# A change to a kernel

A Trainium2 kernel in raw Bass. Each change is traced through the code before it is run; then its result is given, and at the end why.

## The inputs

From the reference program:

~~~python
D_MODEL = 1024
BATCH = 1
SEQ = 1024
DEPTH = 1
HEAD_DIM = 64
RWKV_HEADS = 8
RWKV_WIDTH = RWKV_HEADS * HEAD_DIM
DECAY_LORA = 32
AAA_LORA = 32
ATTN_HEADS = 8
ATTN_WIDTH = ATTN_HEADS * HEAD_DIM
MIX_WIDTH = RWKV_WIDTH + ATTN_WIDTH
Q_RANK = 256
KV_RANK = 128
IDX_HEADS = 4
IDX_DIM = 64
TOPK_MAX = 256
Q_BLOCK = 128
NORM_EPS = 1e-6
LN_EPS = 1e-5
GN_EPS = 64e-5
SHIFT_SIZES = [RWKV_WIDTH, RWKV_WIDTH, RWKV_WIDTH, DECAY_LORA, AAA_LORA]
SHIFT_COLS = sum(SHIFT_SIZES)
IN_SIZES = [SHIFT_COLS, RWKV_WIDTH, Q_RANK, KV_RANK, IDX_DIM, IDX_HEADS, ATTN_WIDTH]
IN_COLS = sum(IN_SIZES)
SHIFT_SPLITS = np.cumsum(SHIFT_SIZES)[:-1].tolist()
IN_SPLITS = np.cumsum(IN_SIZES)[:-1].tolist()
DEPTH_2 = 2
MLA_HEADS = 4
QK_NOPE = 128
QK_ROPE = 64
V_HEAD = 128
Q_RANK_2 = 384
KV_RANK_2 = 256
ROPE_THETA = 10000.0
HG_HEADS = 4
HG_KEY = 128
HG_VAL = 128
HG_CHUNK = 64
MLA_WIDTH = MLA_HEADS * V_HEAD
HG_WIDTH = HG_HEADS * HG_VAL
HG_FDIM = HG_HEADS * HG_KEY
DENSE_FF = 2816
def setup_inputs(seed=0):
    out = dict(first_inputs(seed))
    for name, value in second_inputs(seed + 1).items():
        if name != "x":
            out[name + "_2"] = value
    return out
def setup_inputs(seed=0):
    import zlib
    import numpy as np
    out = dict(_drawn_inputs(seed))
    spreads = {}
    factors = {'k_k': 3.022,
     'kv_norm_g': 3.813,
     'kidx_g': 3.337,
     'kidx_b': 4.185,
     'q_a_norm_2': 4.445,
     'kv_a_norm_2': 3.872,
     'hg_lower_bounds_2': 6.107,
     'hg_out_norm_2': 4.143,
     'ffn_norm_2': 2.842}
    for name, (base, spread) in spreads.items():
        noise = np.random.default_rng([zlib.crc32(name.encode()), seed]).standard_normal(out[name].shape)
        drawn = base * np.exp(spread * noise) if base else spread * noise
        out[name] = __import__('jax').numpy.asarray(drawn.astype(out[name].dtype))
    for name, factor in factors.items():
        out[name] = (out[name] * factor).astype(out[name].dtype)
    return out
~~~

## The kernel

This version passes the check below. Parts that the changes do not touch are left out, as marked.

~~~python
import math
from contextlib import ExitStack
import numpy as np
import concourse.bass as bass
from concourse import mybir
F32 = mybir.dt.float32
F32R = mybir.dt.float32r
I32 = mybir.dt.int32
U32 = mybir.dt.uint32
ALU = mybir.AluOpType
ACT = mybir.ActivationFunctionType
AX = mybir.AxisListType.X
T = 1024
D = 1024
P = 128
NT = T // P
KD = D // P
HALF = 512
NEG = -1.0e30
TAKEN = -3.0e38
CH = 64
NCH = T // CH
LEVELS = 6
TOPK = 256
IDX_HEADS = 4
SLOTS = 256
NEXP = 8
# ... lines 28 to 30 left out
NPASS = (2 * T - NEXP) // ROOM + NEXP
# ... lines 32 to 51 left out
    def __init__(self, eng, sem, base=0):
        self.eng, self.sem, self.base, self.n = eng, sem, base, 0
# ... lines 54 to 60 left out
        self.ps = ctx.enter_context(nc.psum_tensor("ps", [P, 8, HALF], F32))
# ... lines 62 to 64 left out
    def settle(self, eng):
        eng.sem_inc(self.passed, 1)
    def c(self, name, p0=0, p1=P):
        o, w = CST[name]
        return self.cst[p0:p1, o:o + w]
    def v(self, name, j, p0=0, p1=P):
        o, _ = VEC[name]
        return self.vec[p0:p1, o + j:o + j + 1]
    def vs(self, name, p0=0, p1=P):
        o, w = VEC[name]
        return self.vec[p0:p1, o:o + w]
class Stage:
    def __init__(self, core, name):
        self.nc, self.name, self.stack, self.sems = core.nc, name, ExitStack(), []
    def sem(self, name):
        s = self.nc.alloc_semaphore(f"{self.name}_{name}")
        self.sems.append(s)
        return s
    def sb(self, name, shape, dt=F32):
        return self.stack.enter_context(self.nc.sbuf_tensor(f"{self.name}_{name}", shape, dt))
# ... lines 85 to 93 left out
def pairs(eng, count, body, first=0):
    lo, hi = first // 2, count // 2
    if hi - lo > 1:
        with eng.Fori(lo, hi, 1) as i:
            for u in range(2):
                body(2 * i + u, u, i)
    else:
        for i in range(lo, hi):
            for u in range(2):
                body(2 * i + u, u, i)
    if count % 2 and count > first:
        body(count - 1, 0, count // 2)
def load_constants(core):
    nc, d = core.nc, core.dram
    st = Stage(core, "const")
# ... lines 109 to 111 left out
        def _(sp):
            sp.dma_start(core.cst[:, :], d["constants"]).then_inc(loaded, 16)
            sp.dma_start(core.vec[:, :], d["vectors"]).then_inc(loaded, 16)
            sp.wait_ge(loaded, 32)
    st.end()
def norm_transpose(core, name, x, xT, gain, source, out=None, room=None, router=None, moves=()):
    nc = core.nc
    st = Stage(core, name)
# ... lines 120 to 128 left out
    gain_in, summed, mean, root, inverse = (st.sem(x) for x in ("gain_in", "summed", "mean", "root", "inverse"))
    scaled, turned, rounded, placed = (st.sem(x) for x in ("scaled", "turned", "rounded", "placed"))
# ... lines 131 to 228 left out
def gemm_t(core, name, weights, count, kb, xT, dest, first=0, func=ACT.Copy):
    nc = core.nc
    st = Stage(core, name)
# ... lines 232 to 236 left out
        def _(sp):
            def load(n, u):
                src = weights[first + n] if isinstance(n, int) else \
                    weights[bass.ds(n + first, 1)].rearrange("a p n -> p (a n)")
                sp.dma_start(w[:, u, :], src).then_inc(loaded[u], 16)
            for n in range(min(2, count)):
                load(n, n)
            def ahead(n, u, i):
                sp.wait_ge(product, n - 1)
                load(n, u)
            pairs(sp, count, ahead, first=2)
        @block.tensor
        def _(pe):
            def one(n, u, i):
                pe.wait_ge(loaded[u], (i + 1) * 16)
                pe.wait_ge(psum_free, n + 1)
                for k in range(kb):
                    for h in range(2):
                        last = nc.tensor.matmul(core.ps[:, 2 * u + h, :], w[:, u, k * P:(k + 1) * P],
                                                xT[:, k, h * HALF:(h + 1) * HALF], start=(k == 0), stop=(k == kb - 1))
                last.then_inc(product, 1)
            pairs(pe, count, one)
        @block.scalar
        def _(act):
            act.sem_inc(psum_free, 2)
            def one(n, u, i):
                act.wait_ge(product, n + 1)
                nc.scalar.activation(dest(n), core.ps[:, 2 * u:2 * u + 2, :].rearrange("p a n -> p (a n)"),
                                     func).then_inc(psum_free, 1)
            pairs(act, count, one)
# ... lines 267 to 269 left out
    st = Stage(core, name)
    raw = st.sb("raw", [P, 2, KD * P])
# ... lines 272 to 277 left out
    rounded, split, product, psum_free = (st.sem(x) for x in ("rounded", "split", "product", "psum_free"))
# ... lines 279 to 293 left out
        def _(sp):
            def load(n, u):
                src = weights[n] if isinstance(n, int) else weights[bass.ds(n, 1)].rearrange("a p n -> p (a n)")
                sp.dma_start(raw[:, u, :], src).then_inc(loaded[u], 16)
            for n in range(min(2, total)):
                load(n, n)
            def ahead(n, u, i):
                sp.wait_ge(split, n - 1)
                load(n, u)
            pairs(sp, total, ahead, first=2)
# ... lines 304 to 345 left out
        def _(dve):
            def split_block(n, u):
                dve.wait_ge(rounded, n + 1)
                nc.vector.tensor_tensor(low[:, u, :], raw[:, u, :], high[:, u, :].bitcast(F32), ALU.subtract).then_inc(split, 1)
            pairs(dve, total, lambda n, u, i: split_block(n, u))
# ... lines 351 to 353 left out
    st = Stage(core, "operands")
# ... lines 355 to 367 left out
     bounded, inverse, spreaded, turned, unit, products, heads, removed, decayed, grown) = (
        st.sem(x) for x in ("loaded", "zeroed", "ones", "scaled", "step", "own_scaled", "own_step", "keyed", "squared", "lowrank", "lora",
                            "gates", "scanned", "eased", "keys", "lengths", "rooted", "bounded", "inverse", "spread", "turned", "unit",
                            "products", "heads", "removed", "decayed", "grown"))
    with nc.Block("operands") as block:
        @block.sync
        def _(sp):
            sp.dma_start(up[:, 0, :], d["w_up"]).then_inc(loaded, 16)
            sp.dma_start(up[:, 1, :], d["a_up"]).then_inc(loaded, 16)
            sp.wait_ge(loaded, 32)
        @block.gpsimd
        def _(pool):
            nc.gpsimd.memset(bonus[:, :, 0:1], 0.0).then_inc(zeroed, 1)
            for j in range(4):
                pool.wait_ge(eased, j + 1)
                pool.wait_ge(unit, j + 1)
                nc.gpsimd.tensor_tensor(A[:, j, :], A[:, j, :], KK[:, j, :], ALU.mult).then_inc(removed, 1)
# ... lines 385 to 541 left out
    st = Stage(core, "chunks")
# ... lines 543 to 558 left out
    q_ready, q_copied, upd_ready, updated = ([st.sem(f"{x}{g}") for g in range(2)] for x in ("q_ready", "q_copied", "upd_ready", "updated"))
    ps = core.ps
# ... lines 561 to 581 left out
        def _(sp):
            for to, source in moves:
                sp.dma_start(to, source).then_inc(fetched_beside, 16)
            sp.wait_ge(fetched_beside, 16 * len(moves))
# ... lines 586 to 612 left out
            def mm(out, weights, moving, start, stop):
                for h in halves:
                    last = nc.tensor.matmul(out[h], weights[h], moving[h], start=start, stop=stop)
                return last
# ... lines 617 to 841 left out
    st = Stage(core, "rwkv_out")
# ... lines 843 to 852 left out
        st.sem(x) for x in ("loaded", "sums", "centred", "squared", "counted", "meanvar", "rooted", "inverse", "spread", "turned",
                            "scaled", "added", "up", "up_done", "latent_made", "latent_done", "absorbed", "absorb_done"))
    with nc.Block("rwkv_out") as block:
        @block.sync
        def _(sp):
            sp.dma_start(down[:, :, :], d["spill_down"][:, 0:2, :]).then_inc(loaded, 16)
            for n in range(4):
                sp.dma_start(w_uq[:, n, :], d["w_uq"][n]).then_inc(loaded, 16)
            sp.dma_start(latent_T, d["spill_down"][:, 2, :]).then_inc(loaded, 16)
            sp.dma_start(w_uk[:, :, :], d["w_uk"]).then_inc(loaded, 16)
            sp.dma_start(w_uv[:, :, :], d["w_uv"]).then_inc(loaded, 16)
            sp.wait_ge(loaded, 16 * 8)
# ... lines 865 to 978 left out
    st = Stage(core, name)
# ... lines 980 to 983 left out
    mean_ready, centred_done, squared, sums, meansq, rooted, inverse, spreaded, turned, d_link = (
        st.sem(x) for x in ("mean_ready", "centred", "squared", "sums", "meansq", "rooted", "inverse", "spread", "turned", "d_link"))
# ... lines 986 to 1016 left out
        def _(act):
            for i, g in enumerate(groups):
                if g[4]:
                    act.wait_ge(centred_done, 1)
                for b in g[0]:
                    nc.scalar.activation(sq[:, b, :], x[:, b, :], ACT.Square).then_inc(squared, 1)
            for i, g in enumerate(groups):
                act.wait_ge(meansq, i + 1)
                nc.scalar.activation(stat[:, 1, i, :], stat[:, 0, i, :], ACT.Sqrt).then_inc(rooted, 1)
                act.wait_ge(inverse, i + 1)
                nc.scalar.activation(spread[i], stat[:, 2, i, :].unsqueeze(2).to_broadcast([P, NT, P]), ACT.Copy).then_inc(spreaded, 1)
# ... lines 1028 to 1061 left out
    st = Stage(core, name)
    turned, free = st.sem("turned"), st.sem("free")
# ... lines 1064 to 1066 left out
        def _(pe):
            for n, g in enumerate(groups):
                if n >= 2:
                    pe.wait_ge(free, n - 1)
                for m, (_, src) in enumerate(g):
                    last = nc.tensor.transpose(core.ps[:, n % 2, m * P:(m + 1) * P], src, core.c("eye"))
                last.then_inc(turned, 1)
        @block.scalar
        def _(act):
            for n, g in enumerate(groups):
                act.wait_ge(turned, n + 1)
                for m, (dst, _) in enumerate(g):
                    last = nc.scalar.activation(dst, core.ps[:, n % 2, m * P:m * P + dst.shape[1]], ACT.Copy)
                last.then_inc(free, 1)
# ... lines 1081 to 1087 left out
    st = Stage(core, name)
    raw = st.sb("raw", [P, 2, KD * P])
# ... lines 1090 to 1094 left out
    rounded, split, product, psum_free = (st.sem(x) for x in ("rounded", "split", "product", "psum_free"))
# ... lines 1096 to 1120 left out
        def _(sp):
            for n in range(N):
                if n >= 2:
                    sp.wait_ge(split, n - 1)
                sp.dma_start(raw[:, n % 2, :], weights[first + n]).then_inc(loaded[n % 2], 16)
# ... lines 1126 to 1194 left out
        def _(pool):
            for n in range(N):
                u = n % 2
                pool.wait_ge(rounded, n + 1)
                if n >= 2:
                    pool.wait_ge(product, n - 1)
                if n >= 1 and spread(n) > spread(n - 1) + 1:
                    pool.wait_ge(compared, WIDE * (spread(n - 1) + 2))
                nc.gpsimd.tensor_tensor(low[:, u, :], raw[:, u, :], high[:, u, :].bitcast(F32), ALU.subtract).then_inc(split, 1)
# ... lines 1204 to 1274 left out
def attention(core, name, heads, scores, values, masks, scale, outT, fill=False, moves=()):
    nc = core.nc
    st = Stage(core, name)
    masked_s = st.sb("masked", [P, 2, T])
# ... lines 1279 to 1290 left out
            def _(sp):
                for to, source in moves:
                    sp.dma_start(to, source).then_inc(moved, 16)
                sp.wait_ge(moved, 16 * len(moves))
        if fill:
            blank = st.sb("blank", [P, D])
            blanked, filled = st.sem("blanked"), st.sem("filled")
            @block.gpsimd
            def _(pool):
                nc.gpsimd.memset(blank[:, :], 0.0).then_inc(blanked, 1)
            @block.sync
            def _(sp):
                sp.wait_ge(blanked, 1)
                for j in range(NPASS):
                    sp.dma_start(core.dram["y_slot"][j * ROOM:(j + 1) * ROOM, :].rearrange("(b p) n -> p b n", b=3),
                                 blank[0:ROOM // 3, :].unsqueeze(1).to_broadcast([ROOM // 3, 3, D])).then_inc(filled, 16)
                sp.wait_ge(filled, 16 * NPASS)
# ... lines 1308 to 1384 left out
def pair_products(core, name, dst, units, gate=None, scale=1.0, rows=P):
    nc = core.nc
    st = Stage(core, name)
# ... lines 1388 to 1390 left out
        def _(pe):
            for n, parts in enumerate(units):
                if n >= 4:
                    pe.wait_ge(free, n - 3)
                for h in range(2):
                    for m, (w, x) in enumerate(parts):
                        last = nc.tensor.matmul(core.ps[0:rows, 2 * (n % 4) + h, :], w, x[:, h * HALF:(h + 1) * HALF],
                                                start=(m == 0), stop=(m == len(parts) - 1))
                last.then_inc(product, 1)
# ... lines 1400 to 1403 left out
            def _(act):
                for n in range(len(units)):
                    act.wait_ge(product, n + 1)
                    nc.scalar.activation(dst(n), ps(n), ACT.Copy, scale=scale).then_inc(free, 1)
        else:
            @block.vector
            def _(dve):
                for n in range(len(units)):
                    dve.wait_ge(product, n + 1)
                    nc.vector.tensor_tensor(dst(n), ps(n), gate(n), ALU.mult).then_inc(free, 1)
# ... lines 1414 to 1416 left out
    st = Stage(core, name)
# ... lines 1418 to 1420 left out
        def _(sp):
            for dst, src in moves:
                sp.dma_start(dst, src).then_inc(loaded, 16)
            sp.wait_ge(loaded, 16 * len(moves))
    st.end()
def product_and_norm(core, name, xT, weights, source, gain_row, normed, out=None, router=False):
    nc = core.nc
    st = Stage(core, name)
# ... lines 1429 to 1431 left out
    raw = st.sb("raw", [P, 2, HALF])
# ... lines 1433 to 1439 left out
    rows = None if out is None else st.sb("rows", [P, 2, D])
# ... lines 1441 to 1444 left out
    router_in, turned, copied, scored = (st.sem(n) for n in ("router_in", "turned", "copied", "scored"))
# ... lines 1446 to 1448 left out
    (xin, gain_in, rounded, split, used, product, added, summed, eased, mean, root, inverse, scaled, written) = (
        st.sem(n) for n in ("xin", "gain_in", "rounded", "split", "used", "product", "added", "summed", "eased", "mean", "root",
                            "inverse", "scaled", "written"))
# ... lines 1452 to 1594 left out
def lift_and_norm(core, name, w_q, w_k, w_v, down, queries, keys, values, key_rope, table, oT, gain, gated, sq):
    nc = core.nc
    st = Stage(core, name)
    units = [(w_k[n], (3, 4)) for n in range(4)] + [(w_q[n], (0, 1, 2)) for n in range(8)]
    U = len(units)
    raw = st.sb("raw", [P, 2, 3 * P])
# ... lines 1601 to 1616 left out
     v_made, v_placed, squared, sums, gated_done, meansq, rooted, inverse, spreaded, turned, normed) = (
        st.sem(x) for x in ("loaded_v", "rounded", "split", "x_rounded", "x_split", "product", "freed_a", "freed_d", "key_scaled",
                            "key_made", "key_placed", "v_rounded", "v_split", "v_made", "v_placed", "squared", "sums", "gated",
                            "meansq", "rooted", "inverse", "spread", "turned", "normed"))
    with nc.Block(name) as block:
        @block.sync
        def _(sp):
            for n in range(U):
                if n >= 2:
                    sp.wait_ge(split, n - 1)
                sp.dma_start(raw[:, n % 2, 0:size(n)], units[n][0]).then_inc(loaded[n % 2], 16)
                if n == 3:
                    sp.dma_start(raw_v[:, :, :], w_v.rearrange("(k p) n -> p k n", p=P)).then_inc(loaded_v, 16)
# ... lines 1630 to 1725 left out
        def _(dve):
            tt = nc.vector.tensor_tensor
            def split_unit(n):
                dve.wait_ge(rounded, n + 1)
                part = (slice(None), n % 2, slice(0, size(n)))
# ... lines 1731 to 1763 left out
def projections_and_norms(core, name, weights, xT, segments, down, room, z, gains, table=None):
    nc = core.nc
    st = Stage(core, name)
    raw = room[:, 0:2, :]
# ... lines 1768 to 1777 left out
    rounded, split, product, psum_free = (st.sem(x) for x in ("rounded", "split", "product", "psum_free"))
    angles, d_link, reduced, sines = (st.sem(x) for x in ("angles", "d_link", "reduced", "sines"))
    squared, pooled, sums, meansq, rooted, inverse, spreaded, turned = (
        st.sem(x) for x in ("squared", "pooled", "sums", "meansq", "rooted", "inverse", "spread", "turned"))
# ... lines 1782 to 1792 left out
    with nc.Block(name) as block:
        @block.sync
        def _(sp):
# ... lines 1796 to 1802 left out
            def ahead(n, u, i):
                sp.wait_ge(split, n - 1)
                load(n, u)
            pairs(sp, total, ahead, first=2)
        @block.tensor
        def _(pe):
# ... lines 1809 to 1819 left out
            def behind(s):
# ... lines 1821 to 1835 left out
        def _(act):
# ... lines 1837 to 1849 left out
            def behind(s):
# ... lines 1851 to 1869 left out
        def _(dve):
# ... lines 1871 to 1890 left out
            first = segments[0][0] + 2
            summed = segments[0][0] + segments[1][0] + 2
# ... lines 1893 to 1923 left out
def inputs_and_gates(core, name, l, xT, weights, inputs, qk, z, small):
    nc = core.nc
    st = Stage(core, name)
    raw = st.sb("raw", [P, 2, HALF])
# ... lines 1928 to 1932 left out
    rounded, split, used, product = (st.sem(x) for x in ("rounded", "split", "used", "product"))
    shifted, exps, sig, ready, logs, decayed, d_link = (
        st.sem(x) for x in ("shifted", "exps", "sigmoids", "ready", "logs", "decayed", "d_link"))
    tiny = 2.0 ** -60
    with nc.Block(name) as block:
        @block.sync
        def _(sp):
            for k in range(KD):
                if k >= 2:
                    sp.wait_ge(split, k - 1)
                sp.dma_start(raw[:, k % 2, :], weights[k * P:(k + 1) * P, :]).then_inc(loaded[k % 2], 16)
# ... lines 1944 to 1958 left out
        def _(act):
            def round_step(k):
# ... lines 1961 to 1963 left out
                nc.scalar.activation(high[:, k % 2, :], raw[:, k % 2, :], ACT.Copy).then_inc(rounded, 1)
# ... lines 1965 to 1968 left out
            nc.scalar.activation(wide(qk[:, 1]), wide(z), ACT.Sigmoid, scale=-1.0).then_inc(sig, 1)
# ... lines 1970 to 1981 left out
        def _(dve):
            link = Links(dve, d_link)
            tt, ts = nc.vector.tensor_tensor, nc.vector.tensor_scalar
            def split_step(k):
                dve.wait_ge(rounded, k + 1)
                tt(rest[:, k % 2, :], raw[:, k % 2, :], high[:, k % 2, :].bitcast(F32), ALU.subtract).then_inc(split, 1)
            link(tt(low[:, 4, :], core.vs("lb0"), core.vs("lb1"), ALU.max))
            tt(low[:, 0, :], core.vs("lb0"), low[:, 4, :], ALU.subtract).then_inc(shifted, 1)
            tt(low[:, 1, :], core.vs("lb1"), low[:, 4, :], ALU.subtract).then_inc(shifted, 1)
# ... lines 1991 to 2006 left out
            for j in range(4):
                ts(qk[:, 1, j, :], qk[:, 1, j, :], low[:, 7, j:j + 1], None, ALU.mult)
# ... lines 2009 to 2015 left out
            ts(wide(z), wide(z), tiny, None, ALU.max).then_inc(ready, 1)
            split_step(6)
            split_step(7)
            dve.wait_ge(logs, 2)
            tt(wide(z), wide(z), wide(small), ALU.add).then_inc(decayed, 1)
            dve.wait_ge(decayed, 1)
            for b in range(NT):
# ... lines 2023 to 2032 stand in the diff
            for b in range(NT):
                for j in range(4):
                    last = nc.tensor.transpose(core.ps[:, b, j * P:(j + 1) * P], z[:, j, b * P:(b + 1) * P], core.c("eye"))
# ... lines 2036 to 2055 stand in the diff
    ks = st.sb("ks", [P, 2, H, 8, CH])
    prod = st.sb("prod", [P, 2, 7, CH])
    attn = st.sb("attn", [P, 2, CH])
# ... lines 2059 to 2066 stand in the diff
    half = lambda h: slice(64 * (h // 2), 64 * (h // 2) + 64)
    o_psum = ps[:, 6, 256:512].rearrange("p (h n) -> p h n", h=H)
    def skewed(eng, ahead, behind):
        def step(n, u, i):
            ahead(n, u, i)
            behind(n - 1, 1 - u, i - (1 - u))
        ahead(0, 0, 0)
        step(1, 1, 0)
# ... lines 2075 to 2097 stand in the diff
                    pool.wait_ge(s["blank"], 4)
                if not isinstance(n, int) or n >= 1:
                    pool.wait_ge(s["o_ready"], n)
                if not isinstance(n, int) or n >= 2:
                    pool.wait_ge(s["state_new"], n * H)
                core.settle(pool)
                nc.gpsimd.tensor_copy(ends[:, u, :], span[:, u, :, 6, CH - 1]).then_inc(s["ends"], 1)
                if not isinstance(n, int) or n >= 2:
                    pool.wait_ge(s["products"], n - 1)
                    core.settle(pool)
                for l in range(LEVELS):
                    last = nc.gpsimd.tensor_tensor(split(ks[:, u, :, l, :], l, 0), split(span[:, u, :, l, :], l, 0),
                                                   split(qk[:, 1, :, bass.ds(n * CH, CH)], l, 0), ALU.mult)
# ... lines 2111 to 2139 stand in the diff
                pe.wait_ge(s["k_ready"], n + 1)
                pe.wait_ge(s["raw"], 2 * (n + 1))
                core.settle(pe)
                for l in range(7):
                    for h in (0, 2, 1, 3):
                        last = mm(ps[half(h), 4 + h % 2, l * CH:(l + 1) * CH], ks[:, u, h, l, :], qs[:, u, h, l if l < 6 else 7, :],
                                  start=True, stop=True)
                last.then_inc(s["products"], 1)
                pe.wait_ge(s["k_end"], n + 1)
                if not isinstance(n, int) or n >= 1:
                    pe.wait_ge(s["o_stored"], n)
                core.settle(pe)
                for h in (0, 2, 1, 3):
                    last = mm(ps[half(h), 6, (h % 2) * P:(h % 2 + 1) * P], ks[:, u, h, 7, :], core.c("eye"), start=True, stop=True)
                last.then_inc(s["turned"], 1)
# ... lines 2155 to 2161 stand in the diff
                    mm(ps[:, 7, h * P:(h + 1) * P], kt[:, h % 2, :], value[:, u, h * P:(h + 1) * P], start=True, stop=True)
                pe.wait_ge(s["attn_ready"], n + 1)
                pe.wait_ge(s["q_state"], n + 1)
                core.settle(pe)
                for h in range(H):
                    mm(o_psum[:, h, :], state[:, h, :], qs[:, u, h, 6, :], start=True, stop=False)
                    last = mm(o_psum[:, h, :], value[:, u, h * P:(h + 1) * P], attn[:, h % 2, :], start=False, stop=True)
                last.then_inc(s["o_ready"], 1)
            ahead(0, 0, 0)
            ahead(1, 1, 0)
            pairs(pe, NCH - 2, behind)
            behind(NCH - 2, 0, NCH // 2 - 1, sums=False)
            behind(NCH - 1, 1, NCH // 2 - 1, sums=False)
        @block.scalar
        def _(act):
            def ahead(n, u, i):
                cols = bass.ds(n * CH, CH)
                if not isinstance(n, int) or n >= 2:
                    act.wait_ge(s["products"], n - 1)
                nc.scalar.activation(ks[:, u, :, 6, :], qk[:, 1, :, cols], ACT.Copy).then_inc(s["raw"], 1)
                nc.scalar.activation(qs[:, u, :, 7, :], qk[:, 0, :, cols], ACT.Copy).then_inc(s["raw"], 1)
                if not isinstance(n, int) or n >= 2:
                    act.wait_ge(s["q_state"], n - 1)
                    act.wait_ge(s["k_end"], n - 1)
                    act.wait_ge(s["ends"], n - 1)
                    act.wait_ge(s["k_ready"], n - 1)
                act.wait_ge(s["summed"], n + 1)
                nc.scalar.activation(span[:, u, :, :, :].rearrange("p h l n -> p (h l n)"),
                                     ps[:, 0:4, :].rearrange("p a n -> p (a n)"), ACT.Exp).then_inc(s["span_exp"], 1)
            def behind(n, u, i, spans=True):
                act.wait_ge(s["turned"], n + 1)
                act.wait_ge(s["o_ready"], n + 1)
                nc.scalar.activation(kt[:, :, :], ps[:, 6, 0:256].rearrange("p (h n) -> p h n", h=2), ACT.Copy).then_inc(s["k_rows"], 1)
                if spans:
                    ahead(n + 2, u, i + 1)
                act.wait_ge(s["o_ready"], n + 2)
                nc.scalar.activation(oT[:, :, bass.ds(n * CH, CH)], o_psum, ACT.Copy).then_inc(s["o_stored"], 1)
# ... lines 2199 to 2204 left out
        def _(dve):
            def scores(n, u, i):
                dve.wait_ge(s["products"], n + 1)
                if not isinstance(n, int) or n >= 1:
                    dve.wait_ge(s["attn_ready"], n)
                nc.vector.tensor_tensor(prod[:, :, :, :], ps[:, 4:6, :].rearrange("p h (l n) -> p h l n", l=8)[:, :, 0:7],
                                        core.c("decaylevel").rearrange("p (l n) -> p l n", l=7).unsqueeze(1)
                                        .to_broadcast([P, 2, 7, CH]), ALU.mult).then_inc(s["masked"], 1)
                dve.wait_ge(s["masked"], n + 1)
                dve.wait_ge(s["o_ready"], n + 1)
                nc.vector.tensor_reduce(attn[:, :, :], prod[:, :, :, :].rearrange("p h l n -> p h n l"), AX, ALU.add)\
                    .then_inc(s["attn_ready"], 1)
            def factors(n, u, i):
                cols = bass.ds(n * CH, CH)
                dve.wait_ge(s["span_exp"], n + 1)
                if not isinstance(n, int) or n >= 2:
                    dve.wait_ge(s["o_ready"], n)
# ... lines 2222 to 2224 left out
                last.then_inc(s["q_ready"], 1)
                nc.vector.tensor_tensor(qs[:, u, :, 6, :], span[:, u, :, 6, :], qk[:, 0, :, cols], ALU.mult).then_inc(s["q_state"], 1)
            def advance(n, u, i):
                dve.wait_ge(s["o_ready"], n + 2)
                dve.wait_ge(s["ends"], n + 1)
                for h in range(H):
                    nc.vector.scalar_tensor_tensor(state[:, h, :], state[:, h, :], ends[:, u, h:h + 1],
                                                   ps[:, 7, h * P:(h + 1) * P], ALU.mult, ALU.add).then_inc(s["state_new"], 1)
# ... lines 2233 to 2246 left out
def route(core, gates, slots, experts, tiles, index):
    nc, d = core.nc, core.dram
    st = Stage(core, "route")
    logits = st.sb("logits", [P, NT, NEXP])
    top = st.sb("top", [P, NT, 8])
    which = st.sb("which", [P, NT, 8], U32)
# ... lines 2253 to 2265 left out
    first = st.sb("first", [P, NPASS + 1])
    slotf = st.sb("slotf", [P, 2, NT])
    zero = st.sb("zero", [P, (NPASS + 1) * ROOM // P], U32)
    d_link, e_done, counted, cleared, listed, ranked, diffed, numbered, matched, summed, copied, spread = (
        st.sem(x) for x in ("d_link", "exp", "counted", "cleared", "listed", "ranked", "diffed", "numbered", "matched", "summed",
                            "copied", "spread"))
    pairs_of = [(k, b) for k in range(2) for b in range(NT)]
    with nc.Block("route") as block:
        @block.tensor
        def _(pe):
            pe.wait_ge(counted, 2)
            mm = nc.tensor.matmul
# ... lines 2278 to 2293 left out
        def _(act):
            act.wait_ge(diffed, 1)
            nc.scalar.activation(g[:, 1, :], g[:, 0, :], ACT.Exp).then_inc(e_done, 1)
# ... lines 2297 to 2359 left out
        def _(pool):
            nc.gpsimd.iota(count[:, :], pattern=[[1, ROOM]], base=0, channel_multiplier=0).then_inc(numbered, 1)
            nc.gpsimd.memset(zero[:, :], 0).then_inc(cleared, 1)
            pool.wait_ge(cleared, 1)
            nc.gpsimd.dma_start(d["slot_token"].rearrange("(p n) one -> p (n one)", p=P), zero[:, :]).then_inc(listed, 16)
            pool.wait_ge(listed, 16)
    st.end()
def swiglu_passes(core, name, NC, weights, out, experts=None, tiles=None, residual=None):
    nc, d = core.nc, core.dram
    st = Stage(core, name)
    NB, AHEAD = 4, 2
# ... lines 2371 to 2373 left out
    raw = st.sb("raw", [P, NB, 3, D])
# ... lines 2375 to 2390 left out
        st.sem(x) for x in ("summed", "y_loaded", "indexed", "gathered", "turned", "x_high", "x_low", "rounded", "split", "product", "silu", "hid_made",
                            "hid_rounded", "hid_split", "down", "y_scalar", "y_vector", "written"))
    ps = core.ps
# ... lines 2394 to 2420 left out
    with nc.Block(name) as block:
        @block.sync
        def _(sp):
# ... lines 2424 to 2441 left out
            else:
                first = sp.value_load(experts[0:1, 0:1], min_val=0, max_val=NEXP - 1)
# ... lines 2444 to 2654 left out
def expert_passes(core, name, NC, weights, out, experts, tiles, slots, index):
    nc, d = core.nc, core.dram
    st = Stage(core, name)
    NB, NR, AHEAD, UNITS = 4, 2, 2, 6
    KEPT = MAIN + P
    assert NC % NB == 0
    raw = st.sb("raw", [P, NR, 3, D])
# ... lines 2662 to 2676 left out
        st.sem(x) for x in ("indexed", "gathered", "turned", "x_high", "x_low", "rounded", "split", "gate", "up", "silu", "hid_made",
                            "hid_rounded", "hid_split", "down", "y_main", "y_rest", "tail_moved", "written", "padded", "tokens", "scattered"))
# ... lines 2679 to 2702 left out
    with nc.Block(name) as block:
# ... lines 2704 to 2754 left out
        def _(pe):
# ... lines 2756 to 2767 left out
            def one_pass(j, width):
                pe.wait_ge(x_low, UNITS * (j + 1))
                core.settle(pe)
                def down_tile(v, a, first, last_one):
                    for h in range(2):
                        c = slice(h * HALF, (h + 1) * HALF)
                        if a < 2:
                            rows = slice(a * P, (a + 1) * P)
# ... lines 2776 to 2837 left out
        def _(act):
# ... lines 2839 to 2843 left out
            def place(a, h, n):
                first, count = tile_cols(a)
# ... lines 2846 to 2889 left out
        def _(dve):
# ... lines 2891 to 2896 left out
            def place(a, h, n):
                first, count = tile_cols(a)
                dve.wait_ge(x_high, n)
                part = (slice(None), slice(4 * h, 4 * h + 4), slice(first, first + count))
# ... lines 2901 to 2942 left out
def combine_and_norm(core, x, source, gates, slots, gain_row, out):
    nc, d = core.nc, core.dram
    st = Stage(core, "combine")
    rows = st.sb("rows", [P, 2 * NT, D])
# ... lines 2947 to 2955 left out
        def _(sp):
            for b in range(NT):
                sp.dma_start(x[:, b, :], source[b * P:(b + 1) * P, :]).then_inc(loaded[b], 16)
            sp.dma_start(gain[:, :], gain_row.to_broadcast([P, D])).then_inc(gain_in, 16)
            for b in range(NT):
                sp.wait_ge(normed, b + 1)
                sp.dma_start(out[b * P:(b + 1) * P, :], x[:, b, :]).then_inc(written, 16)
            sp.wait_ge(written, 16 * NT)
        @block.gpsimd
        def _(pool):
            for n in range(2 * NT):
                b, k = divmod(n, 2)
                nc.gpsimd.indirect_dma_start(rows[:, n, :], None, d["y_slot"],
                                             bass.IndirectOffsetOnAxis(ap=slots[:, k, b:b + 1], axis=0)).then_inc(gathered[n], 16)
        @block.scalar
        def _(act):
            for b in range(NT):
                act.wait_ge(added, 2 * b + 2)
                if b >= 2:
                    act.wait_ge(squared, b - 1)
                nc.scalar.activation(junk[:, b % 2, :], x[:, b, :], ACT.Square, accum_out=stat[:, 0, b:b + 1]).then_inc(squared, 1)
                act.wait_ge(mean, b + 1)
                nc.scalar.activation(stat[:, 2, b:b + 1], stat[:, 1, b:b + 1], ACT.Sqrt).then_inc(root, 1)
# ... lines 2979 to 3008 left out
def build(nc, dram, dump=None, until=None):
    with ExitStack() as ctx:
# ... lines 3011 to 3013 left out
        with nc.sbuf_tensor("rope_table", [P, T], F32) as table:
# ... lines 3015 to 3025 left out
def expert_ffn(core, source, out):
    nc, d = core.nc, core.dram
    with nc.sbuf_tensor("gates", [P, 2, NT], F32) as gates, nc.sbuf_tensor("slots", [P, 2, NT], U32) as slots, \
            nc.sbuf_tensor("experts_of", [P, NPASS + 1], U32) as experts, nc.sbuf_tensor("tiles", [P, NPASS + 1], U32) as tiles:
        with nc.sbuf_tensor("index", [P, 3], U32) as index:
            route(core, gates, slots, experts, tiles, index)
            expert_passes(core, "experts", EFF // P, d["experts"], d["y_slot"], experts, tiles, slots, index)
        with nc.sbuf_tensor("moe_y", [P, NT, D], F32) as x:
            combine_and_norm(core, x, source, gates, slots, d["final_norm"], out)
def split_tensors(core, stack, name, shape):
    return tuple(stack.enter_context(core.nc.sbuf_tensor(f"{name}_{part}", shape, F32R)) for part in ("high", "low"))
def mix_layer(core, l, table, source, out, dump):
    nc, d = core.nc, core.dram
    with ExitStack() as s1:
        sb = lambda name, shape: s1.enter_context(nc.sbuf_tensor(f"{name}{l}", shape, F32))
        mixT = sb("mixT", [P, 8, T])
        rest = s1.enter_context(ExitStack())
        down, z = (rest.enter_context(nc.sbuf_tensor(f"{name}{l}", [P, n, T], F32)) for name, n in (("down", 6), ("z", 4)))
        with ExitStack() as s2:
            sb2 = lambda name, shape: s2.enter_context(nc.sbuf_tensor(f"{name}{l}", shape, F32))
            qk = sb2("qk", [P, 2, 4, T])
            inputs = as_rows(mixT[:, 0:4, :])
            with ExitStack() as s3:
                xT = split_tensors(core, s3, f"xT{l}", [P, KD, T])
                norm_transpose(core, f"mix_norm{l}", as_rows(qk[:, :, :, :].rearrange("p a j n -> p (a j) n")), xT, f"mix_row{l}", source,
                               room=mixT[:, 2:7, :], moves=[(mixT[:, u, :], d[f"w_in{l}"][u]) for u in range(2)])
                projections_and_norms(core, f"proj{l}", d[f"w_in{l}"], xT,
                                      [(6, ACT.Copy, lambda n: at(down, n)), (4, ACT.Silu, lambda n: at(qk[:, 0], n)),
                                       (4, ACT.Copy, lambda n: at(z, n)), (2, ACT.Silu, lambda n: at(mixT[:, 4:6], n)),
# ... lines 3055 to 3063 stand in the diff
            queries = sb2("queries", [P, 4, T])
            keys = sb2("keys", [P, 4, T])
            key_rope = sb2("key_rope", [P, T])
            lift_and_norm(core, f"lift{l}", d[f"w_q{l}"], d[f"w_k{l}"], d[f"w_v{l}"], down, queries, keys, values, key_rope[:, :], table,
                          z, core.v(f"hgn{l}", 0), mixT[:, 4:8, :], mixT[:, 0:4, :])
            attention(core, f"mla{l}", 4,
                      lambda n, b: [(queries[:, n, b * P:(b + 1) * P], keys[:, n, :]),
                                    (down[:, n, b * P:(b + 1) * P], key_rope[:, :])],
# ... lines 3072 to 3080 left out
def first_block(core, dump):
    nc, d = core.nc, core.dram
    with nc.sbuf_tensor("big", [P, 5, 4, T], F32) as big:
        flat = big[:, :, :, :].rearrange("p a j n -> p (a j) n")
        with nc.sbuf_tensor("masks", [P, offset(NT) - offset(TOPK // P)], F32) as masks, nc.sbuf_tensor("small", [P, T], F32) as small:
            down, queries, relu = flat[:, 0:4, :], flat[:, 8:10, :], flat[:, 10:12, :]
            with nc.sbuf_tensor("index_weight", [P, NT, IDX_HEADS], F32) as weight, ExitStack() as s2:
# ... lines 3088 to 3102 left out
            with nc.sbuf_tensor("space", [P, 8, T], F32) as space, nc.sbuf_tensor("bonus", [P, 4, T], F32) as bonus,                     nc.sbuf_tensor("decay_end", [P, 4, NCH], F32) as decay_end:
# ... lines 3104 to 3108 left out
                with nc.sbuf_tensor("latent_rows", [P, NT, P], F32) as latent, nc.sbuf_tensor("value_up", [P, 8, P], F32) as w_uv:
# ... lines 3110 to 3129 left out
        def _(pe):
            for b in range(NT):
                last = nc.tensor.transpose(core.ps[:, b // 4, (b % 4) * P:(b % 4 + 1) * P], small[:, b * P:(b + 1) * P], core.c("eye"))
            last.then_inc(turned, 1)
        @block.scalar
        def _(act):
            act.wait_ge(turned, 1)
            for b in range(NT):
                o = (b % 4) * P + 64
                nc.scalar.activation(weight[:, b, :], core.ps[:, b // 4, o:o + IDX_HEADS], ACT.Copy, scale=IDX_HEADS ** -0.5)
# ... lines 3140 to 3148 left out
def constants():
# ... lines 3150 to 3152 left out
    def put(name, value):
        o, w = CST[name]
        value = np.asarray(value, np.float32)
# ... lines 3156 to 3178 left out
def laid_out(a):
# ... lines 3180 to 3190 left out
    def put(name, value):
        o, wd = VEC[name]
        value = np.asarray(value).reshape(-1)
        value = np.concatenate([value, np.zeros(wd * P - value.size, value.dtype)])
# ... lines 3195 to 3260 left out
~~~

## The check

Each version is built for the chip and then run in the instruction-level simulator with its race detector on. The run must end, and the outputs must be finite and agree with the reference within bounds. A version can fail by a data race, a semaphore race, a deadlock, NaN or inf, wrong values, a read of memory that it has not written, or a refusal by the build. The simulator fills memory that was never written with NaN and refuses most reads of bytes that still belong to an earlier tile.

## Change 1, to the kernel above

~~~diff
--- before.py
+++ after.py
@@ -2023,10 +2023,10 @@
                 dve.wait_ge(product, b + 1)
                 nc.vector.tensor_copy(inputs[:, b, :], core.ps[:, b, :])
     st.end()
-def decay_rows(core, name, z, log_decays):
+def decay_rows(core, name, z, log_high, spans):
     nc = core.nc
     st = Stage(core, name)
-    turned = st.sem("turned")
+    turned, rounded = st.sem("turned"), st.sem("rounded")
     with nc.Block(name) as block:
         @block.tensor
         def _(pe):
@@ -2036,20 +2036,22 @@
                 last.then_inc(turned, 1)
         @block.scalar
         def _(act):
-            for b in range(0, NT, 2):
+            for b in range(NT):
                 act.wait_ge(turned, b + 1)
-                nc.scalar.activation(log_decays[:, b, :], core.ps[:, b, :], ACT.Copy)
+                nc.scalar.activation(log_high[:, b, :], core.ps[:, b, :], ACT.Copy).then_inc(rounded, 1)
         @block.vector
         def _(dve):
-            for b in range(1, NT, 2):
-                dve.wait_ge(turned, b + 1)
-                nc.vector.tensor_copy(log_decays[:, b, :], core.ps[:, b, :])
+            nc.vector.tensor_copy(spans[:, :], core.c("spans"))
+            for b in range(NT):
+                dve.wait_ge(rounded, b + 1)
+                nc.vector.tensor_tensor(z[:, :, b * P:(b + 1) * P], core.ps[:, b, :].rearrange("p (j n) -> p j n", j=4),
+                                        log_high[:, b, :].bitcast(F32).rearrange("p (j n) -> p j n", j=4), ALU.subtract)
     st.end()
-def gated_chunks(core, name, qk, log_decays, inputs, oT):
+def gated_chunks(core, name, qk, log_high, spans, inputs, oT):
     nc = core.nc
     st = Stage(core, name)
     H = 4
-    decays = st.sb("decays", [P, 2, 2 * P])
+    decays = st.sb("decays", [P, 2, 2, 2 * P], F32R)
     value = st.sb("value", [P, 2, HALF])
     span = st.sb("span", [P, 2, H, 8, CH])
     qs = st.sb("qs", [P, 2, H, 8, CH])
@@ -2059,8 +2061,9 @@
     kt = st.sb("kt", [P, 2, P])
     state = st.sb("state", [P, H, P])
     ends = st.sb("ends", [P, 2, H])
-    names = ("decays_in", "value_in", "state_new", "summed", "span_exp", "q_ready", "k_ready", "raw", "k_end", "products", "masked",
-             "attn_ready", "q_state", "ends", "blank", "turned", "k_rows", "o_ready", "o_stored")
+    decays_in, value_in = ([st.sem(f"{x}{u}") for u in range(2)] for x in ("decays_in", "value_in"))
+    names = ("state_new", "summed", "span_exp", "q_ready", "k_ready", "raw", "k_end", "products", "masked",
+             "attn_ready", "q_state", "ends", "blank", "turned", "k_rows", "o_ready", "o_stored", "value_blank")
     s = {x: st.sem(x) for x in names}
     ps = core.ps
     split = lambda x, l, side: x.rearrange("p h (b two n) -> p h b two n", two=2, n=1 << l)[:, :, :, side]
@@ -2075,23 +2078,37 @@
         pairs(eng, NCH, step, first=2)
         behind(NCH - 1, 1, NCH // 2 - 1)
     with nc.Block(name) as block:
+        @block.sync
+        def _(sp):
+            def ahead(n, u, i):
+                if not isinstance(n, int) or n >= 2:
+                    sp.wait_ge(s["summed"], n - 1)
+                    core.settle(sp)
+                rows = slice(64 * u, 64 * u + 64)
+                for m in range(2):
+                    c = slice(256 * m, 256 * m + 256)
+                    half_rows = slice(64 * m, 64 * m + 64)
+                    sp.dma_start(decays[half_rows, u, 0, :].bitcast(F32), log_high[rows, bass.ds(i, 1), c].bitcast(F32).rearrange("p b n -> p (b n)"))\
+                        .then_inc(decays_in[u], 16)
+                    sp.dma_start(decays[half_rows, u, 1, :].bitcast(F32).rearrange("p (j n) -> p j n", j=2),
+                                 oT[rows, 2 * m:2 * m + 2, bass.ds(i * P, P)]).then_inc(decays_in[u], 16)
+            def behind(n, u, i):
+                if isinstance(n, int) and n == 0:
+                    sp.wait_ge(s["value_blank"], 1)
+                else:
+                    sp.wait_ge(s["o_ready"], n)
+                    core.settle(sp)
+                rows = slice(64 * u, 64 * u + 64)
+                for m in range(2):
+                    c = slice(256 * m, 256 * m + 256)
+                    sp.dma_start(value[64 * m:64 * m + 64, u, c], inputs[rows, bass.ds(i, 1), c].rearrange("p b n -> p (b n)"))\
+                        .then_inc(value_in[u], 16)
+            skewed(sp, ahead, behind)
         @block.gpsimd
         def _(pool):
             nc.gpsimd.memset(state[:, :, :], 0.0).then_inc(s["state_new"], H)
             pool.wait_ge(s["state_new"], H)
-            nc.gpsimd.memset(value[:, :, :], 0.0).then_inc(s["value_in"], 1)
-            pool.wait_ge(s["value_in"], 1)
-            def ahead(n, u, i):
-                if not isinstance(n, int) or n >= 2:
-                    pool.wait_ge(s["summed"], n - 1)
-                    core.settle(pool)
-                rows = slice(64 * u, 64 * u + 64)
-                for m in range(2):
-                    c = slice(256 * m, 256 * m + 256)
-                    nc.gpsimd.tensor_copy(decays[64 * m:64 * m + 64, u, :], log_decays[rows, bass.ds(i, 1), c].rearrange("p b n -> p (b n)"))\
-                        .then_inc(s["decays_in"], 1)
-                    pool.wait_ge(s["decays_in"], 2 * n + m + 1)
-                    core.settle(pool)
+            nc.gpsimd.memset(value[:, :, :], 0.0).then_inc(s["value_blank"], 1)
             def behind(n, u, i):
                 pool.wait_ge(s["span_exp"], n + 1)
                 if isinstance(n, int) and n < 2:
@@ -2111,29 +2128,23 @@
                 last.then_inc(s["k_ready"], 1)
                 nc.gpsimd.tensor_tensor(ks[:, u, :, 7, :], span[:, u, :, 7, :], qk[:, 1, :, bass.ds(n * CH, CH)], ALU.mult)\
                     .then_inc(s["k_end"], 1)
-                pool.wait_ge(s["k_end"], n + 1)
-                core.settle(pool)
-                rows = slice(64 * u, 64 * u + 64)
-                for m in range(2):
-                    c = slice(256 * m, 256 * m + 256)
-                    nc.gpsimd.tensor_copy(value[64 * m:64 * m + 64, u, c], inputs[rows, bass.ds(i, 1), c].rearrange("p b n -> p (b n)"))\
-                        .then_inc(s["value_in"], 1)
-                    pool.wait_ge(s["value_in"], 2 * n + m + 2)
-                    core.settle(pool)
-            skewed(pool, ahead, behind)
+            behind(0, 0, 0)
+            behind(1, 1, 0)
+            pairs(pool, NCH, behind, first=2)
         @block.tensor
         def _(pe):
             mm = nc.tensor.matmul
             pe.sem_inc(s["o_ready"], 1)
             def ahead(n, u, i):
-                pe.wait_ge(s["decays_in"], 2 * n + 2)
+                pe.wait_ge(decays_in[u], 64 * i + 64)
                 if not isinstance(n, int) or n >= 1:
                     pe.wait_ge(s["span_exp"], n)
                 core.settle(pe)
                 for h in (0, 2, 1, 3):
                     p0 = 64 * (h // 2)
-                    last = mm(ps[:, h, :], decays[p0:p0 + 64, u, (h % 2) * P:(h % 2 + 1) * P], core.c("spans", p0, p0 + 64),
-                              start=True, stop=True)
+                    for part in range(2):
+                        last = mm(ps[:, h, :], decays[p0:p0 + 64, u, part, (h % 2) * P:(h % 2 + 1) * P], spans[p0:p0 + 64, :],
+                                  start=part == 0, stop=part == 1)
                 last.then_inc(s["summed"], 1)
             def behind(n, u, i, sums=True):
                 pe.wait_ge(s["q_ready"], n + 1)
@@ -2155,7 +2166,7 @@
                 if sums:
                     ahead(n + 2, u, i + 1)
                 pe.wait_ge(s["k_rows"], n + 1)
-                pe.wait_ge(s["value_in"], 2 * (n + 1) + 1)
+                pe.wait_ge(value_in[u], 32 * i + 32)
                 pe.wait_ge(s["state_new"], (n + 1) * H)
                 core.settle(pe)
                 for h in range(H):
@@ -3055,9 +3066,10 @@
                                        (2, ACT.Silu, lambda n: at(mixT[:, 6:8], n))],
                                       down, mixT[:, 0:4, :], z, (f"qa{l}", f"kva{l}"), table[:, :] if l == 0 else None)
                 inputs_and_gates(core, f"inputs{l}", l, xT, d[f"w_hi{l}"], inputs, qk, z, mixT[:, 0:4, :])
-            log_decays = sb2("log_decays", [P, NT, HALF])
-            decay_rows(core, f"decay_rows{l}", z, log_decays)
-            gated_chunks(core, f"gated{l}", qk, log_decays, inputs, z)
+            log_high = s2.enter_context(nc.sbuf_tensor(f"log_high{l}", [P, NT, HALF], F32R))
+            spans = s2.enter_context(nc.sbuf_tensor(f"spans{l}", [P, HALF], F32R))
+            decay_rows(core, f"decay_rows{l}", z, log_high, spans)
+            gated_chunks(core, f"gated{l}", qk, log_high, spans, inputs, z)
         with ExitStack() as s2:
             sb2 = lambda name, shape: s2.enter_context(nc.sbuf_tensor(f"{name}{l}", shape, F32))
             values = sb2("values", [P, NT, HALF])
~~~

### Trace

1. Hunks in order.
 - `decay_rows`: takes `z, log_high, spans` and gains semaphore `rounded`. ACT copies all eight PSUM banks to `log_high` (F32R). DVE copies the `spans` constant and writes the remainder over `z`.
 - `gated_chunks` tensors: `decays` becomes [P, 2, 2, 256] F32R.
 - Semaphores: `decays_in` and `value_in` become one per slot, and `value_blank` is new.
 - A sync stream of DMAs replaces the pool copies. Pool runs only `behind`.
 - PE: two accumulating F32R matmuls per head in banks 0 to 3, with new waits.
 - `mix_layer`: allocates `log_high` and `spans`, and passes both on.

2. Does DVE overwrite `z` while PE still transposes it? The transposes for b read `z[:, j, b * P:(b + 1) * P]`, then raise `turned`. ACT waits `turned >= b + 1` and raises `rounded`; DVE waits `rounded >= b + 1`, then writes those columns. For b=0, PE may be on b=1, columns 128 to 255, which are disjoint. At b=7 the chain is the same.

3. PSUM in that stage: bank b is written by PE, then read by ACT, then by DVE after `rounded`. Meanwhile ACT is on bank b+1. No bank is shared at one time. The subtraction has one PSUM and one SBUF input, which the Trainium skill's PSUM page allows (at most one tensor input from PSUM). Shapes: [128, 4, 128] on output and both inputs.

4. Layout of the remainder: PSUM row p of bank b is time b*128+p, with features j*128+n. So `z[p, j, b*128+n]` holds the low part for that time. Chunk n=2i+u reads `oT[rows, 2 * m:2 * m + 2, bass.ds(i * P, P)]` with rows 64u to 64u+63, which is features 256m to 256m+255. The high part reads `log_high[rows, i, 256m:256m+256]`. Both land in `decays[64m:64m+64, u, part, 0:256]`. Parts, halves and columns are all written, so no NaN remains. Head h reads partitions 64*(h//2) and columns (h%2)*128, the same placement as before.

5. `oT` is `z`, and ACT stores results there. Does the store of chunk 0 (columns 0 to 63, all partitions) destroy low data that chunk 1 needs from block 0? ACT stores after `o_ready >= 2`. PE raises that after `ahead(1, 1, 0)`, which waited `decays_in[1] >= 64`, all four DMAs of chunk 1. A middle trip: chunk 6 stores columns 384 to 447 of block 3; chunk 7 also reads block 3, and PE waited for chunk 7's load in `behind(5)`. Chunk 15 stores after every read. Chunk 8's load reads block 4, disjoint from a store of chunk 6. Ordered by the PE wait and the increment on the completed matmul.

6. Counts on `decays_in[u]`: four DMAs of 16 make 64 per chunk. PE waits `64 * i + 64`: chunk 0 is 64, chunk 2 (called with i+1=1) is 128, chunk 15 is 512. Can a later DMA fill an earlier count, the hazard the DMA page of the Trainium skill warns of? SP's chunk n waits `summed >= n - 1`, which is chunk n-2's matmuls done, themselves after PE's wait on that slot. So no two chunks are in flight on one slot's semaphore. The same wait protects the slot's bytes.

7. Counts on `value_in[u]`: two DMAs make 32; PE waits `32 * i + 32`, last 256. SP waits `o_ready >= n`. The initial 1 plus one per chunk means chunk n-2 is finished. For n=2 that is 2, chunk 0 done. For n=1 it is 1, the slot's first use. The memset of both slots is ordered by SP's `value_blank` wait before n=0; n=1 follows on the same sequencer. PE sees the zero blocks through `value_in`, which follows the memset.

8. Index arithmetic in `skewed`: at i=1, u=0 it calls `ahead(2,0,1)` and `behind(1,1,0)`; at u=1 `ahead(3,1,1)` and `behind(2,0,1)`. The tail is `behind(15,1,7)`. All blocks match n//2.

9. Does the single SP stream deadlock? SP order: a0, a1, b0, a2 (summed 1), b1, a3 (summed 2), b2 (o_ready 2), a4 (summed 3). PE `behind(0)` needs load 2 and value 0, both issued before SP needs `o_ready` 2. PE `behind(2)` needs load 4, which follows b2 and needs only chunk 0 finished and chunk 2 summed, done inside PE `behind(0)`. In general load n+2 needs chunk n-2 finished and chunk n summed; both precede PE's request. No cycle.

10. Removed pool waits: `k_end` guarded only the value copy that followed. Rewriting `ks[..., 7, :]` still waits `o_ready >= n`, so chunk n-2's turn is complete; levels 0 to 5 wait `products`; `ends` waits `state_new >= n * H`. ACT still waits `k_end`, `ends` and `k_ready` before reusing `span`. Pool's calls 0, 1, then 2 to 15 cover every chunk. Any use of the old names in left-out lines is unseen.

11. Matmul form: for each h, part 0 has `start` true and part 1 `stop`, back to back in bank h. Row tile and bank are the same, and with the two parts back to back no other group clears the bits between. Rows of 512 fp32 fill one bank. `span_exp >= n` guards reuse of the banks.

12. Values: high plus remainder reconstructs the fp32 value. The remainder in `z` is fp32, not rounded before its bytes become an F32R operand. If the matmul drops low bits, the loss is relative to an already small remainder, far below the bounds.

13. Operand legality: DMA from SP cannot cast, and the DMA page of the Trainium skill says a float32r destination always casts. For `decays` both sides are F32, through `.bitcast(F32)` wherever the tensor is F32R, so there is no cast. Could the build refuse an F32R matmul operand whose bytes come from a DMA typed F32? The Trainium skill does not say; this stays a residual risk. `spans` is written by a DVE copy typed F32R before the read, in the previous block.

14. Space: growth is 2 KiB for `decays` plus 2 KiB for `spans`. Visible: mixT 32, down 24, z 16, qk 32, log_high 16, spans 2, table 4, stage about 63, so about 189 KiB beside the constants, under about 208. Constants' full size is left out.

15. Weighing: no ordering, count or layout fault appears. The riskiest new access is the low part living in `z` while `oT` is stored there; `pe.wait_ge(decays_in[u], 64 * i + 64)`, ahead of the `o_ready` increment, closes it. What remains is a possible refusal over the F32R operand written through a bitcast. The forecast is a pass.

Verdict before the run: it passes the check (chance of passing: 77 in 100).

### Result

The version passed the check. It also gave the right result on a Trainium2 chip.

## Why change 1 passed

A near version failed with a semaphore race:

~~~text
SemaphoreRace: PE (I-10168) waits for semaphore $101 gated0_decays_in >= 64, which can be met by SP (I-9959) (incremented it to 16), SP (I-9960) (incremented it to 32), SP (I-9961) (incremented it to 48), SP (I-9962) (incremented it to 64) and also by SP (I-9963) (incremented it to 80), SP (I-9964) (incremented it to 96), SP (I-9965) (incremented it to 112), SP (I-9966) (incremented it to 128): on hardware the wait may pass after either.
~~~

From that version to this one:

~~~diff
--- before.py
+++ after.py
@@ -2062,5 +2062,6 @@
     state = st.sb("state", [P, H, P])
     ends = st.sb("ends", [P, 2, H])
-    names = ("decays_in", "value_in", "state_new", "summed", "span_exp", "q_ready", "k_ready", "raw", "k_end", "products", "masked",
+    decays_in, value_in = ([st.sem(f"{x}{u}") for u in range(2)] for x in ("decays_in", "value_in"))
+    names = ("state_new", "summed", "span_exp", "q_ready", "k_ready", "raw", "k_end", "products", "masked",
              "attn_ready", "q_state", "ends", "blank", "turned", "k_rows", "o_ready", "o_stored", "value_blank")
     s = {x: st.sem(x) for x in names}
@@ -2089,7 +2090,7 @@
                     half_rows = slice(64 * m, 64 * m + 64)
                     sp.dma_start(decays[half_rows, u, 0, :].bitcast(F32), log_high[rows, bass.ds(i, 1), c].bitcast(F32).rearrange("p b n -> p (b n)"))\
-                        .then_inc(s["decays_in"], 16)
+                        .then_inc(decays_in[u], 16)
                     sp.dma_start(decays[half_rows, u, 1, :].bitcast(F32).rearrange("p (j n) -> p j n", j=2),
-                                 oT[rows, 2 * m:2 * m + 2, bass.ds(i * P, P)]).then_inc(s["decays_in"], 16)
+                                 oT[rows, 2 * m:2 * m + 2, bass.ds(i * P, P)]).then_inc(decays_in[u], 16)
             def behind(n, u, i):
                 if isinstance(n, int) and n == 0:
@@ -2102,5 +2103,5 @@
                     c = slice(256 * m, 256 * m + 256)
                     sp.dma_start(value[64 * m:64 * m + 64, u, c], inputs[rows, bass.ds(i, 1), c].rearrange("p b n -> p (b n)"))\
-                        .then_inc(s["value_in"], 16)
+                        .then_inc(value_in[u], 16)
             skewed(sp, ahead, behind)
         @block.gpsimd
@@ -2136,5 +2137,5 @@
             pe.sem_inc(s["o_ready"], 1)
             def ahead(n, u, i):
-                pe.wait_ge(s["decays_in"], 64 * n + 64)
+                pe.wait_ge(decays_in[u], 64 * i + 64)
                 if not isinstance(n, int) or n >= 1:
                     pe.wait_ge(s["span_exp"], n)
@@ -2166,5 +2167,5 @@
                     ahead(n + 2, u, i + 1)
                 pe.wait_ge(s["k_rows"], n + 1)
-                pe.wait_ge(s["value_in"], 32 * (n + 1))
+                pe.wait_ge(value_in[u], 32 * i + 32)
                 pe.wait_ge(s["state_new"], (n + 1) * H)
                 core.settle(pe)
~~~

The place most easily broken is the count on which PE starts reading `decays`. Each chunk issues four DMAs of 16 with `.then_inc(decays_in[u], 16)`, and PE waits `pe.wait_ge(decays_in[u], 64 * i + 64)`.

SP issues chunk 0's and chunk 1's loads with no wait between them, so eight DMAs are in flight. In the near version all eight raised one semaphore, `gated0_decays_in`. The message names the wait `>= 64` as one that I-9959 to I-9962 can meet and also I-9963 to I-9966, which are chunk 1's four.

The rule is in the message and on the skill's DMA page: DMAs finish independently, and a shared count can pass before the earlier one has landed, so each in-flight slot that is waited for on its own needs its own semaphore. Here slot 0 and slot 1 count apart. Within a slot, `sp.wait_ge(s["summed"], n - 1)` holds chunk n's load until chunk n-2's sums are done, which follow PE's own wait on that slot.

`value_in[u]` is split the same way, 32 per chunk, guarded by `sp.wait_ge(s["o_ready"], n)`. The message does not name it; the shared form would likely have met the same report, since chunk 1's load waits only for the initial 1.

The trace in hindsight. Step 6 decided it, with step 7 for `value_in`: per-slot counts 64, 128 and 512, and no two chunks in flight on one semaphore.

The result settles step 13's doubt about F32R bytes written through `bitcast(F32)`: the build accepted them, and the chip gave the right result. It also settles that the unprinted part of the constants fits, which step 14 left open, and step 10's doubt about old semaphore names in left-out lines. Those two steps rested partly on lines not printed.

To carry over. When compute-engine copies become DMAs into a two-slot buffer, check that no two slots' DMAs in flight raise the same semaphore, and that each slot's next load waits for an event after the consumer's own wait.
